# A change to a kernel

A Trainium2 kernel in raw Bass. Each change is traced through the code before it is run; then its result is given, and at the end why.

## The inputs

From the reference program:

~~~python
D_MODEL = 1024
BATCH = 1
SEQ = 1024
DEPTH = 1
DEC_BATCH = 8
DEC_SEQ = 4
PAST_LEN = 4096
PAGE_SIZE = 128
N_META = 16
MIX_WIDTH = D_MODEL
GLA_HEADS = 4
GLA_DV = MIX_WIDTH // 2 // GLA_HEADS
GLA_DK = GLA_DV // 2
GLA_GATE_RANK = 16
GLA_TAU = 16.0
GLA_CHUNK = 64
MLA_HEADS = 8
MLA_DV = MIX_WIDTH // 2 // MLA_HEADS
MLA_NOPE = 64
MLA_ROPE = 32
MLA_Q_LORA = 384
MLA_KV_LORA = 256
MLA_SCALE = (MLA_NOPE + MLA_ROPE) ** -0.5
ROPE_BASE = 10000.0
Q_BLOCK = 128
D_FF = 2816
CONV_W = 3
DN_ALPHA = (2.0 * DEPTH) ** 0.25
DN_BETA = (8.0 * DEPTH) ** -0.25
NORM_EPS = 1e-5
NEG_INF = -1e30
IN_SIZES = (GLA_HEADS * GLA_DK, GLA_HEADS * GLA_DK, GLA_HEADS * GLA_DV, GLA_HEADS * GLA_DV,
            GLA_GATE_RANK, MLA_Q_LORA, MLA_KV_LORA, MLA_ROPE)
IN_OFFSETS = tuple(int(o) for o in np.cumsum(IN_SIZES)[:-1])
IN_COLS = int(sum(IN_SIZES))
V_START = 2 * GLA_HEADS * GLA_DK
V_END = V_START + GLA_HEADS * GLA_DV
kernel_name = 'hymba_gla_mla_deepnorm_step'
~~~

The reference program's inputs, by name, type and shape:

~~~text
x_prompt: float32 [1, 1024, 1024]
x_sample: float32 [8, 4, 1024]
cache_ckv: float32 [320, 128, 256]
cache_krope: float32 [320, 128, 32]
page_table: int32 [8, 32]
state_gla: float32 [8, 4, 64, 128]
state_conv: float32 [8, 2, 2816]
meta_tokens: float32 [16, 1024]
ln_emb_g: float32 [1024]
ln_emb_b: float32 [1024]
w_in: float32 [1024, 2224]
w_gate_up: float32 [16, 256]
b_gate: float32 [256]
gla_norm_g: float32 [128]
mla_q_norm_g: float32 [384]
mla_kv_norm_g: float32 [256]
w_uq: float32 [384, 768]
w_uk: float32 [256, 512]
w_uv: float32 [256, 512]
w_o: float32 [1024, 1024]
ln1_g: float32 [1024]
ln1_b: float32 [1024]
w_ffn_in: float32 [1024, 5632]
conv_w: float32 [3, 2816]
conv_b: float32 [2816]
w_down: float32 [2816, 1024]
ln2_g: float32 [1024]
ln2_b: float32 [1024]
~~~

## The kernel

This version passes the check below. Parts that the changes do not touch are left out, as marked.

~~~python
from contextlib import ExitStack
import numpy as np
import concourse.bass as bass
from concourse import mybir
ALU = mybir.AluOpType
ACT = mybir.ActivationFunctionType
AX = mybir.AxisListType
F32 = mybir.dt.float32
F32R = mybir.dt.float32r
I32 = mybir.dt.int32
P = 128
D = 1024
KC = D // P
SEQ = 1024
N_META = 16
DEC_B, DEC_T = 8, 4
NS = DEC_B * DEC_T
T = NS + N_META + SEQ
ROWS0 = NS + N_META
NT = 1 + SEQ // P
# ... lines 21 to 30 left out
DFF = 2816
FC = DFF // P
# ... lines 33 to 38 left out
NB = ((0, 358), (358, 358), (716, 356))
# ... lines 40 to 47 left out
def shape_constants():
    c = np.zeros((P, C_N), np.float32)
    c[:, C_ID:C_ID + P] = np.eye(P, dtype=np.float32)
    pos = np.concatenate([PAST + np.tile(np.arange(DEC_T), DEC_B), np.arange(N_META + SEQ)]).astype(np.float32)
# ... lines 52 to 70 left out
    seg = np.array([t // DEC_T if t < NS else DEC_B for t in range(ROWS0)])
# ... lines 72 to 80 left out
def build(nc, ins, outs):
    with ExitStack() as ctx:
        base = 16512
        limit = 229344 - base
        def at(name, shape, off, dt=F32):
            n = int(np.prod(shape[1:])) * 4
            assert off + n <= limit, (name, off, n, limit)
            return nc.alloc_sbuf_tensor_at(name, list(shape), dt, offset=base + off)
        def sem(name):
            return ctx.enter_context(nc.semaphore(name))
        ps = ctx.enter_context(nc.psum_tensor("ps", [P, 8, 512], F32))
# ... lines 92 to 101 left out
        E0 = 14688
# ... lines 103 to 105 left out
        hT_hi = at("hT_hi", [P, KC, T], E0, F32R)
        hT_lo = at("hT_lo", [P, KC, T], E0 + 34304, F32R)
        W_AT = (O_RING, O_RING + 16384, O_V + 2048)
        w_raw = [at(f"w_raw{i}", [P, KC, 256], o) for i, o in enumerate(W_AT)]
        w_lo = [at(f"w_lo{i}", [P, KC, 256], o, F32R) for i, o in enumerate(W_AT)]
        w_hi = [at(f"w_hi{i}", [P, KC, 256], o + 8192, F32R) for i, o in enumerate(W_AT)]
# ... lines 112 to 116 left out
        qlat = at("qlat", [P, 2, DEC_B, MH, DEC_T], 5440)
# ... lines 118 to 131 left out
        gain_loaded = sem("gain_loaded")
        x_loaded = [sem(f"x_loaded{i}") for i in range(XS)]
        h_stored = [sem(f"h_stored{i}") for i in range(XS)]
        stats_done = sem("stats_done")
# ... lines 136 to 140 left out
        rstd_done = sem("rstd_done")
# ... lines 142 to 155 left out
        def dve_settle(ins):
            steps["dve"] += 1
            ins.then_inc(dve_step, 1)
            nc.vector.wait_ge(dve_step, steps["dve"])
        def pool_settle(ins):
            steps["pool"] += 1
            ins.then_inc(pool_step, 1)
            nc.gpsimd.wait_ge(pool_step, steps["pool"])
        def act_settle(ins):
            steps["act"] += 1
            ins.then_inc(act_step, 1)
            nc.scalar.wait_ge(act_step, steps["act"])
        def mm3(out, a, b, start, stop):
            (ah, al), (bh, bl) = a, b
            nc.tensor.matmul(out, ah, bh, start=start, stop=False)
            nc.tensor.matmul(out, ah, bl, start=False, stop=False)
            return nc.tensor.matmul(out, al, bh, start=False, stop=stop)
# ... lines 173 to 187 left out
        def load_x(sp, n):
# ... lines 189 to 192 left out
            if i == 0:
                sp.dma_start(xs[n % XS][0:NS, :], ins["x_sample"].rearrange("b t d -> (b t) d")).then_inc(x_loaded[n % XS], 16)
                sp.dma_start(xs[n % XS][NS:ROWS0, :], ins["meta_tokens"]).then_inc(x_loaded[n % XS], 16)
            else:
                sp.dma_start(xs[n % XS][:, :], ins["x_prompt"][0, P * (i - 1):P * i, :]).then_inc(x_loaded[n % XS], 16)
        def x_count(n):
            return 16 * (n // XS + 1) + (16 if AB_TILES[n] == 0 else 0)
        def load_w(sp, s):
# ... lines 201 to 203 left out
            sp.dma_start(w_raw[W_SLOT[s]][:, :, 0:n],
                         ins["w_in"][:, c:c + n].rearrange("(k p) n -> p k n", p=P)).then_inc(w_loaded[W_SLOT[s]], 16)
# ... lines 206 to 214 left out
        def sp_ab(sp):
# ... lines 216 to 221 left out
            sp.dma_start(consts[:, P:C_N], ins["c_f32"][:, P:C_N]).then_inc(const_loaded, 16)
            sp.dma_start(gmask[:, :], ins["c_mask"]).then_inc(const_loaded, 16)
            sp.dma_start(kvg[:, :], ins["mla_kv_norm_g"].rearrange("(a d) -> a d", a=1).broadcast_to((P, KVL))).then_inc(const_loaded, 16)
            for name, src in (("q_norm", ins["mla_q_norm_g"]), ("b_gate", ins["b_gate"]), ("gla_norm", ins["gla_norm_g"]),
                              ("conv_w", ins["conv_w"].rearrange("j f -> (j f)")), ("conv_b", ins["conv_b"])):
                n = src.shape[0] // P
                sp.dma_start(vrow[V_ROWS[name]:V_ROWS[name] + n, :], src.rearrange("(r c) -> r c", c=P)).then_inc(const_loaded, 16)
            sp.dma_start(lane[:, :], ins["c_lane"]).then_inc(const_loaded, 16)
            sp.dma_start(ptab[:, :], ins["page_table"].rearrange("b (s q) -> (b s) q", q=4)).then_inc(const_loaded, 16)
# ... lines 231 to 238 left out
            sp.dma_start(wgu[:, :], ins["w_gate_up"]).then_inc(gla_loaded, 16)
            sp.dma_start(scanm[:, :], ins["c_scan"]).then_inc(gla_loaded, 16)
# ... lines 241 to 252 left out
        def norm_apply(j, n, x, g=lng, b=lnb):
            dve_settle(nc.vector.scalar_tensor_tensor(out=x, in0=x, scalar=stat[0:n, 16 * j + 12:16 * j + 13],
                                                      in1=g[0:n, :], op0=ALU.subtract, op1=ALU.mult))
            return nc.vector.scalar_tensor_tensor(out=x, in0=x, scalar=stat[0:n, 16 * j + 14:16 * j + 15],
                                                  in1=b[0:n, :], op0=ALU.mult, op1=ALU.add)
        def dve_ab(dve):
# ... lines 259 to 267 left out
            for j in range(NT):
# ... lines 269 to 273 left out
                norm_stats(j, n, xs[j % XS][0:n, :]).then_inc(stats_done, 1)
# ... lines 275 to 278 left out
                if j == 0:
                    dve.wait_ge(gain_loaded, 48)
                dve.wait_ge(rstd_done, j + 1)
                norm_apply(j, n, xs[j % XS][0:n, :]).then_inc(h_ready, 1)
            dve.wait_ge(const_loaded, N_CONST)
            nc.vector.tensor_scalar(pagef[:, :, :], ptab[:, :].unsqueeze(2).broadcast_to((DEC_B * N_PAGES // 4, 4, 32)), 32.0, None,
# ... lines 285 to 287 left out
            nc.vector.tensor_scalar(row_at[:, :], ps[:, 1, P:P + DEC_B * N_PAGES // 4], lane[:, 0:1], None, add).then_inc(pages_ready, 1)
# ... lines 289 to 348 left out
        def rstd(pool, j):
            pool.wait_ge(stats_done, j + 1)
            norm_rstd(j, rows(AB_TILES[j])).then_inc(rstd_done, 1)
# ... lines 352 to 376 left out
        def mm_group(pe, g):
# ... lines 378 to 384 left out
            if kind in "qk":
                m, b = what
                c, n = NB[b]
                for k in range(KC):
                    last = mm3(ps[:, bank, 0:n], [x[:, k, P * m:P * m + P] for x in w],
                               [x[:, k, c:c + n] for x in (hT_hi, hT_lo)], k == 0, k == KC - 1)
            else:
                c = col0(what)
                for k in range(KC):
                    last = mm3(ps[:, bank, 0:n], [x[:, k, c:c + P] for x in (hT_hi, hT_lo)],
                               [x[:, k, 0:n] for x in w], k == 0, k == KC - 1)
            last.then_inc(group_done, 1)
        def pe_ab(pe):
            pe.wait_ge(gain_loaded, 48)
# ... lines 399 to 417 left out
            n = DEC_B * N_PAGES // 4
# ... lines 419 to 439 left out
        def gate_logits(pe, j):
            m, b = divmod(j, 3)
            c, n = NB[b]
# ... lines 443 to 448 left out
        def act_ab(act):
            act.dma_start(ident, ins["c_f32"][:, 0:P]).then_inc(gain_loaded, 16)
            for t, name in ((lng, "ln_emb_g"), (lnb, "ln_emb_b")):
                act.dma_start(t[:, :], ins[name].rearrange("(a d) -> a d", a=1).broadcast_to((P, D))).then_inc(gain_loaded, 16)
            def out_group(g):
# ... lines 454 to 461 left out
                if kind in "qk":
                    m, b = what
                    c, n = NB[b]
# ... lines 465 to 526 left out
        def logit_out(act, j):
            m, b = divmod(j, 3)
            c, n = NB[b]
# ... lines 530 to 558 left out
        ptab = at("ptab", [DEC_B * N_PAGES // 4, 4], O_DECAY + 64, I32)
        pagef = at("pagef", [DEC_B * N_PAGES // 4, 4, 32], O_DECAY + 128)
        row_at = at("row_at", [P, DEC_B * N_PAGES // 4], 3520, I32)
# ... lines 562 to 565 left out
        s_in = at("s_in", [P, 2, DEC_B, GV], E0 + 93184)
        vz = [at(f"vz{i}", [ROWS0, 9, 2, GV], o) for i, o in enumerate((E0 + 30016, E0 + 55360))]
        catT = at("catT", [P, KC, T], E0 + 68608)
# ... lines 569 to 571 left out
        qbz = at("qbz", [P, 2, DEC_B, ROWS0], E0 + 14912)
# ... lines 573 to 605 left out
        mult, add, sub = ALU.mult, ALU.add, ALU.subtract
# ... lines 607 to 611 left out
        def sp_c(sp):
            sp.wait_ge(group_done, last_group[7] + 1)
            for m in range(2):
                sp.dma_start(s_in[:, m, :, :], ins["state_gla"][:, 2 * m:2 * m + 2, :, :]
                             .rearrange("b h d e -> (h d) b e")).then_inc(gla_loaded, 16)
        def pe_c(pe):
# ... lines 618 to 645 left out
            def outputs(i):
                r, c0 = rows(i), col0(i)
# ... lines 648 to 651 left out
                for m in range(2):
# ... lines 653 to 656 left out
                    if i == 0:
                        for b in range(DEC_B):
                            for e in range(2):
                                p = GK * e
                                last = nc.tensor.matmul(ps[0:ROWS0, 4 + e, o:o + GV], qbz[p:p + GK, m, b, :],
                                                        s_in[p:p + GK, m, b, :], start=False, stop=b == DEC_B - 1)
                    else:
                        for c in range(2):
                            slot = (2 * (i - 1) + c) % 4
                            for e in range(2):
                                p = GK * e
                                last = nc.tensor.matmul(ps[CH * c:CH * c + CH, 4 + e, o:o + GV],
                                                        qb[p:p + GK, m, c0 + CH * c:c0 + CH * c + CH],
                                                        sst[slot][p:p + GK, m, :], start=False, stop=True)
                last.then_inc(o_done, 1)
            def turn(i):
                r = rows(i)
                pe.wait_ge(og_ready, i + 1)
                if i >= 1:
                    pe.wait_ge(og_out, i)
                for h in range(GH):
                    last = nc.tensor.transpose(ps[:, 7, P * h:P * h + r], ogb[i % 2][0:r, h // 2, h % 2, :],
                                               ident[0:r, 0:r])
                last.then_inc(og_turned, 1)
# ... lines 681 to 698 left out
            for i in range(1, NT + 2):
# ... lines 700 to 709 left out
                if i == 1:
                    turn(0)
                if 1 <= i - 2 < NT:
                    turn(i - 2)
# ... lines 714 to 765 left out
        def dve_c(dve):
# ... lines 767 to 772 left out
            for m in range(2):
                for b in range(DEC_B):
# ... lines 775 to 822 left out
            for m in range(2):
                dve.wait_ge(u_done, m + 1)
                for b in range(DEC_B):
# ... lines 826 to 886 left out
        reach.update({key: tile_of(sum(NB[key[2]])) for key in blocks})
# ... lines 888 to 911 left out
        def sp_d(sp):
            sp.wait_ge(group_done, len(groups))
            sp.dma_start(w_uk[:, :, :], ins["w_uk"].rearrange("(k p) n -> p k n", p=P)).then_inc(mla_loaded, 16)
            sp.wait_ge(u_done, 2)
            sp.dma_start(w_uv_p[:, :, :], ins["w_uv"].rearrange("(k p) n -> p k n", p=P)).then_inc(mla_loaded, 16)
            sp.wait_ge(state_ready, 2)
            sp.wait_ge(state_stored, 32)
            sp.dma_start(w_uq[:, :, :, :], ins["w_uq"].rearrange("(k p) (h d) -> p k h d", p=P, d=QD)).then_inc(mla_loaded, 16)
        def pe_prep(pe):
            pe.wait_ge(og_out, NT)
            pe.wait_ge(mla_loaded, 48)
            for g, key in enumerate(prep):
# ... lines 924 to 947 left out
                elif kind == "kn":
                    out_of_psum(pe, ("ckv", reach[key]))
                    c, n = NB[key[2]]
# ... lines 951 to 966 left out
                elif kind == "qn":
                    pe.wait_ge(uq_scaled, 1)
                    c, n = NB[key[2]]
# ... lines 970 to 981 left out
        def act_prep(act):
# ... lines 983 to 985 left out
            for g, key in enumerate(prep):
# ... lines 987 to 1001 left out
                elif kind in ("kn", "qn"):
                    c, n = NB[key[2]]
# ... lines 1004 to 1011 left out
                else:
                    for c in range(2):
                        last = nc.scalar.activation(qlat[:, c, :, :, :].rearrange("p b h t -> p h b t"),
                                                    ps[:, bank, 256 * c:256 * c + 256]
                                                    .rearrange("p (h b t) -> p h b t", h=MH, b=DEC_B), ACT.Copy)
                last.then_inc(prep_act, 1)
        def dve_prep(dve):
# ... lines 1019 to 1026 left out
            for g, key in enumerate(prep):
# ... lines 1028 to 1038 left out
                elif kind in ("kn", "qn"):
                    c, n = NB[key[2]]
# ... lines 1041 to 1297 left out
        SETS = DEC_B // 4 * N_PAGES // 4
# ... lines 1299 to 1309 left out
        olT = at("olT", [P, 2, DEC_B, MH, DEC_T], E0 + 109056)
# ... lines 1311 to 1329 left out
        wo_hi = at("wo_hi", [P, KC, D], E0, F32R)
        wo_lo = at("wo_lo", [P, KC, D], E0 + 35840, F32R)
        wo_raw = at("wo_raw", [P, KC, D], E0 + 35840)
# ... lines 1333 to 1348 left out
        def load_latents(z):
            for b in range(4):
                nc.gpsimd.indirect_dma_start(ring_c[z % SLOTS][:, b, :, :].rearrange("p j c -> p (j c)"), None,
                                             ins["cache_ckv"].rearrange("n (p j) c -> (n p) (j c)", j=4),
                                             rows_of(z, b)).then_inc(set_loaded[z % SLOTS], 16)
        def load_rotary(z):
            for b in range(4):
                nc.gpsimd.indirect_dma_start(ring_r[z % R_SLOTS][:, b, :], None,
                                             ins["cache_krope"].rearrange("n (p j) c -> (n p) (j c)", j=4),
                                             rows_of(z, b)).then_inc(rope_loaded[z % R_SLOTS], 16)
        def load_wo(h):
            nc.sync.dma_start(wo_raw[:, 4 * h:4 * h + 4, :], ins["w_o"][512 * h:512 * h + 512, :]
                              .rearrange("(k p) n -> p k n", p=P)).then_inc(wo_loaded[h], 16)
        def sp_e(sp):
            sp.wait_ge(prep_done, index[("qn", 3, 2)] + 1)
            sp.dma_start(w_uv[:, :, :], ins["w_uv"].rearrange("(k p) n -> p k n", p=P)).then_inc(mla_loaded, 16)
            sp.dma_start(wide[:, :], ins["c_wide"]).then_inc(mla_loaded, 16)
# ... lines 1366 to 1487 left out
        def act_e(act):
# ... lines 1489 to 1526 left out
                if k < n:
                    exps(k)
            act.wait_ge(spv_done, N_S - 1)
            for h in (1, 0):
                act.wait_ge(wo_loaded[h], 16)
                nc.scalar.activation(wo_hi[:, 4 * h:4 * h + 4, :], wo_raw[:, 4 * h:4 * h + 4, :], ACT.Copy).then_inc(wo_high, 1)
            for g in range(2):
                act.wait_ge(so_turned, g + 1)
                nc.scalar.activation(olT[:, :, 4 * g:4 * g + 4, :, :].rearrange("p c b h t -> p c (b h t)"),
                                     ps[:, 6, 0:256].rearrange("p (c r) -> p c r", c=2), ACT.Copy).then_inc(so_out, 1)
            act.wait_ge(so_turned, 3)
            nc.scalar.activation(catT[:, GH:KC, 0:NS], ps[:, 0, 0:P].rearrange("p (k t) -> p k t", k=4),
                                 ACT.Copy).then_inc(so_out, 1)
        def dve_e(dve):
            dve.wait_ge(o_out, N_JOBS)
            dve.wait_ge(latent_stored, 96)
            def maxes(k):
                g, s, z = s_steps[k]
                dve.wait_ge(ss_done, k + 1)
                n = NS if s is None else 512
                x = ps[:, 4 + k % 2, 0:n]
                m = sst_m[:, k, M_MAX:M_MAX + 1]
                if s is None:
                    dve_settle(nc.vector.tensor_tensor(x, x, consts[:, C_SN + NS * g:C_SN + NS * g + NS], add))
                dve_settle(nc.vector.tensor_reduce(m, x, AX.X, ALU.max))
                if s is not None:
                    dve_settle(nc.vector.tensor_tensor(m, m, sst_m[:, k - 1, M_MAX:M_MAX + 1], ALU.max))
                nc.vector.tensor_scalar(sst_m[:, k, M_NEG:M_NEG + 1], m, -MLA_SCALE, None, mult).then_inc(smax_done, 1)
            def pack_rotary(z):
                dve.wait_ge(rope_loaded[z % R_SLOTS], 64 * (z // R_SLOTS + 1))
                if z >= 2:
                    dve.wait_ge(past_turned, N_TURN * (z - 2) + 5)
                nc.vector.tensor_copy(ring_p[z % 2][:, :, :, :],
                                      ring_r[z % R_SLOTS][:, :, :].rearrange("p b (j r) -> p j b r", j=4)).then_inc(rope_packed, 1)
            def accumulate(k):
                g, s, z = s_steps[k]
                a = sst_m[:, k, M_ALPHA:M_ALPHA + 1]
                dve.wait_ge(sprob_done, k + 1)
                l = sst_m[:, k, M_L:M_L + 1]
                if s is None:
                    last = nc.vector.tensor_copy(l, sst_m[:, k, M_SUM:M_SUM + 1])
                else:
                    last = nc.vector.scalar_tensor_tensor(out=l, in0=sst_m[:, k - 1, M_L:M_L + 1], scalar=a,
                                                          in1=sst_m[:, k, M_SUM:M_SUM + 1], op0=mult, op1=add)
                dve_settle(last)
                dve.wait_ge(spv_done, k + 1)
                o = oacc[g][:, :]
                if s is None:
                    last = nc.vector.tensor_copy(o, ps[:, 7, 0:KVL])
                else:
                    last = nc.vector.scalar_tensor_tensor(out=o, in0=o, scalar=a, in1=ps[:, 7, 0:KVL], op0=mult, op1=add)
                last.then_inc(sacc_done, 1)
                dve.wait_ge(sacc_done, k + 1)
                if s == 7:
                    dve_settle(nc.vector.reciprocal(sst_m[:, k, M_SUM:M_SUM + 1], l))
                    nc.vector.tensor_scalar(o, o, sst_m[:, k, M_SUM:M_SUM + 1], None, mult).then_inc(so_scaled, 1)
            n = len(s_steps)
            for k in range(n + 1):
                if k < n and s_steps[k][1] is not None:
                    z = s_steps[k][2]
                    pack_rotary(z)
                    for m, t in turns(z):
                        if turn_engine(m) == "dve":
                            take_out(dve, nc.vector.tensor_copy, t, z, m).then_inc(past_dve, 1)
                if k >= 1:
                    accumulate(k - 1)
                if k < n:
                    maxes(k)
        cs_hi = [at(f"cs_hi{i}", [P, KC, P], E0 + 102912 + 8192 * i, F32R) for i in range(2)]
        cs_lo = [at(f"cs_lo{i}", [P, KC, P], E0 + 107008 + 8192 * i, F32R) for i in range(2)]
        hr = [at(f"hr{i}", [P, D], E0 + 119296 + 4096 * i) for i in range(2)]
        h1T_hi = at("h1T_hi", [P, KC, T], E0 + 127936, F32R)
        h1T_lo = at("h1T_lo", [P, KC, T], E0 + 162240, F32R)
# ... lines 1600 to 1605 stand in the diff
        h1_ready = sem("h1_ready")
        h1_stored = [sem(f"h1_stored{i}") for i in range(2)]
        h1_turned = sem("h1_turned")
# ... lines 1609 to 1614 stand in the diff
            return rows(F_TILES[i])
        def sp_f(sp):
            sp.wait_ge(ss_done, N_S - 1)
            load_wo(0)
            sp.wait_ge(so_out, 3)
            for t, name in ((lng, "ln1_g"), (lnb, "ln1_b")):
                sp.dma_start(t[:, :], ins[name].rearrange("(a d) -> a d", a=1).broadcast_to((P, D))).then_inc(gain_loaded, 16)
            for i in range(XS):
                sp.wait_ge(h_stored[i], 16 * (3 if i == 0 else 2))
            for i in range(NT):
                if i >= 2:
                    sp.wait_ge(h1_stored[i % 2], 16 * (i // 2))
                    sp.wait_ge(h1_turned, 2 * (i - 1))
                r = frows(i)
                sp.dma_start(hr[i % 2][0:r, :], h_res[fcol(i):fcol(i) + r, :]).then_inc(hr_loaded[i % 2], 16)
        def act_f(act):
            def cat_hi(i):
                if i >= 2:
                    act.wait_ge(mix_done, 2 * (i - 1))
                c = fcol(i)
                nc.scalar.activation(cs_hi[i % 2][:, :, :], catT[:, :, c:c + P], ACT.Copy).then_inc(cat_high, 1)
            def h1_hi(i):
                c, r = fcol(i), frows(i)
                for h in range(2):
                    act.wait_ge(h1_turned, 2 * i + h + 1)
                    nc.scalar.activation(h1T_hi[:, 4 * h:4 * h + 4, c:c + r],
                                         ps[:, 4 + h, :].rearrange("p (k t) -> p k t", k=4)[:, :, 0:r],
                                         ACT.Copy).then_inc(h1_high, 1)
# ... lines 1643 to 1652 stand in the diff
                nc.vector.tensor_tensor(wo_lo[:, 4 * h:4 * h + 4, :], wo_raw[:, 4 * h:4 * h + 4, :],
                                        wo_hi[:, 4 * h:4 * h + 4, :].bitcast(F32), sub).then_inc(wo_split, 1)
            def cat_lo(i):
                c = fcol(i)
                dve.wait_ge(cat_high, i + 1)
                nc.vector.tensor_tensor(cs_lo[i % 2][:, :, :], catT[:, :, c:c + P], cs_hi[i % 2][:, :, :].bitcast(F32),
                                        sub).then_inc(cat_split, 1)
            def h1_lo(i):
                c, r = fcol(i), frows(i)
                for h in range(2):
                    dve.wait_ge(h1_high, 2 * i + h + 1)
# ... lines 1664 to 1688 stand in the diff
                pe.wait_ge(cat_split, i + 1)
                if i >= 2:
# ... lines 1691 to 1697 stand in the diff
                r = frows(i)
                pe.wait_ge(h1_ready, i + 1)
                for h in range(2):
                    if i >= 1:
                        pe.wait_ge(h1_split, 2 * (i - 1) + h + 1)
                    for k in range(4):
# ... lines 1704 to 1715 stand in the diff
                x = hr[i % 2][0:r, :]
                pool.wait_ge(stats_done, NT + i + 1)
                norm_rstd(i, r).then_inc(rstd_done, 1)
                pool.wait_ge(h1_ready, i + 1)
                pool.dma_start(h1_res[fcol(i):fcol(i) + r, :], x).then_inc(h1_stored[i % 2], 16)
        f_raw = [at(f"f_raw{i}", [P, 4, 2, P], E0 + 4096 * i) for i in range(2)]
        f_hi = [at(f"f_hi{i}", [P, 4, 2, P], E0 + 8192 + 8192 * i, F32R) for i in range(2)]
        f_lo = [at(f"f_lo{i}", [P, 4, 2, P], E0 + 12288 + 8192 * i, F32R) for i in range(2)]
        EXT = DEC_B * (DEC_T + 2)
        ext = at("ext", [P, EXT + 2 + N_META + SEQ], E0 + 24576)
# ... lines 1726 to 1732 stand in the diff
        old_turned = sem("old_turned")
        old_out = sem("old_out")
        f_loaded = [sem(f"f_loaded{i}") for i in range(2)]
        f_high = sem("f_high")
        f_split = sem("f_split")
        f_used = sem("f_used")
        a_mm = sem("a_mm")
        ext_zeroed = sem("ext_zeroed")
        ext_old = sem("ext_old")
        ext_ready = sem("ext_ready")
        tap_done = sem("tap_done")
        conv_done = sem("conv_done")
        silu_done = sem("silu_done")
        g_done = sem("g_done")
        new_kept = sem("new_kept")
        def after_chunks(eng, done, c):
            if not (isinstance(c, int) and c == 0):
                eng.wait_ge(done, c)
        def load_unit(sp, c, h):
            w = ins["w_ffn_in"].rearrange("(k p) (u f) -> p k u f", p=P, u=2)
# ... lines 1753 to 1777 stand in the diff
            last.then_inc(old_turned, 1)
            def chunk(c):
                for h in range(2):
                    pe.wait_ge(f_split, 2 * c + (h + 1))
                    for u in range(2):
                        if h == 0:
                            after_chunks(pe, (ext_ready, g_done)[u], c)
                        for b, (c0, n) in enumerate(NB):
                            for k in range(4):
                                last = mm3(ps[:, 3 * u + b, 0:n], [x[h][:, k, u, :] for x in (f_hi, f_lo)],
                                           [x[:, 4 * h + k, c0:c0 + n] for x in (h1T_hi, h1T_lo)],
                                           h == 0 and k == 0, h == 1 and k == 3)
# ... lines 1790 to 1806 stand in the diff
            nc.scalar.activation(flat[:, 192:352], ps[:, 7, 0:160], ACT.Copy).then_inc(old_out, 1)
            act.wait_ge(ext_zeroed, 1)
            def body(c, more):
                if more:
                    act.wait_ge(f_used, 2 * c + 1)
                    high(act, c + 1, 0)
                else:
                    act.wait_ge(f_split, 2 * FC)
                    step_high(act, 0)
                act.wait_ge(a_mm, c + 1)
                after_chunks(act, conv_done, c)
                after_chunks(act, new_kept, c)
                nc.scalar.activation(ext[:, 0:EXT].rearrange("p (b j) -> p b j", b=DEC_B)[:, :, 2:],
                                     ps[:, 0, 0:NS].rearrange("p (b t) -> p b t", b=DEC_B), ACT.Copy)
                nc.scalar.activation(ext[:, EXT + 2:EXT + 2 + 326], ps[:, 0, NS:358], ACT.Copy)
                nc.scalar.activation(ext[:, EXT + 328:EXT + 686], ps[:, 1, 0:358], ACT.Copy)
                nc.scalar.activation(ext[:, EXT + 686:EXT + 1042], ps[:, 2, 0:356], ACT.Copy).then_inc(ext_ready, 1)
                act.wait_ge(ext_ready, c + 1)
                act.wait_ge(ext_old, c + 1)
                after_chunks(act, g_done, c)
                nc.scalar.activation(conv[:, :], ext[:, 2:2 + LC], ACT.Identity, bias=vcol[:, bass.ds(c + V_ROWS["conv_b"], 1)],
                                     scale=vcol[:, bass.ds(c + V_ROWS["conv_w"] + 2 * FC, 1)]).then_inc(tap_done, 1)
                act.wait_ge(conv_done, c + 1)
                nc.scalar.activation(conv[:, :], conv[:, :], ACT.Silu).then_inc(silu_done, 1)
                if more:
                    act.wait_ge(f_used, 2 * c + 2)
                    high(act, c + 1, 1)
            body(0, True)
            with act.Fori(1, FC - 1) as c:
                body(c, True)
            body(FC - 1, False)
        def low(dve, c, h):
            dve.wait_ge(f_high, 2 * c + (h + 1))
# ... lines 1840 to 1847 stand in the diff
                    low(dve, c + 1, 0)
                else:
                    step_low(dve, 0)
                dve.wait_ge(tap_done, c + 1)
                for j in (1, 0):
                    last = nc.vector.scalar_tensor_tensor(out=conv[:, :], in0=ext[:, j:j + LC],
                                                          scalar=vcol[:, bass.ds(c + V_ROWS["conv_w"] + j * FC, 1)],
                                                          in1=conv[:, :], op0=mult, op1=add)
                    if j:
                        last.then_inc(mid_tap, 1)
                        dve.wait_ge(mid_tap, c + 1)
                    else:
                        last.then_inc(conv_done, 1)
                dve.wait_ge(silu_done, c + 1)
                dve.wait_ge(f_used, 2 * c + 2)
                g = gT[:, bass.ds(c, 1), :]
                nc.vector.tensor_tensor(g[:, 0, 0:NS].rearrange("p (b t) -> p b t", b=DEC_B),
                                        conv[:, 0:EXT].rearrange("p (b j) -> p b j", b=DEC_B)[:, :, 0:DEC_T],
                                        ps[:, 3, 0:NS].rearrange("p (b t) -> p b t", b=DEC_B), mult)
                nc.vector.tensor_tensor(g[:, 0, NS:358], conv[:, EXT:EXT + 326], ps[:, 3, NS:358], mult)
                nc.vector.tensor_tensor(g[:, 0, 358:716], conv[:, EXT + 326:EXT + 684], ps[:, 4, 0:358], mult)
                nc.vector.tensor_tensor(g[:, 0, 716:T], conv[:, EXT + 684:EXT + 1040], ps[:, 5, 0:356], mult).then_inc(g_done, 1)
                if more:
                    low(dve, c + 1, 1)
            body(0, True)
            with dve.Fori(1, FC - 1) as c:
                body(c, True)
            body(FC - 1, False)
# ... lines 1876 to 1882 stand in the diff
            def body(c):
                after_chunks(pool, conv_done, c)
                nc.gpsimd.tensor_copy(e[:, :, 0:2], oldT[:, bass.ds(c, 1), :, :].rearrange("p a b j -> p (a b) j")
                                      ).then_inc(ext_old, 1)
                pool.wait_ge(ext_ready, c + 1)
                nc.gpsimd.tensor_copy(newT[:, bass.ds(c, 1), 0:16].rearrange("p a (b j) -> p (a b) j", b=DEC_B), e[:, :, 4:6])
                nc.gpsimd.tensor_copy(newT[:, bass.ds(c, 1), 16:18].rearrange("p a j -> p (a j)"),
                                      ext[:, EXT + 1040:EXT + 1042]).then_inc(new_kept, 1)
            body(0)
            with pool.Fori(1, FC) as c:
                body(c)
        H_GROUPS = ((1, 2, 3), (4, 5, 6), (7, 8))
        PAIRS = ((3, 0, 1), (2, 3, 0), (1, 2))
        DEC_BANK, TURN_BANK = 2, 3
        RAW, SPL = 4, 3
        d_raw = [at(f"d_raw{i}", [P, D], o) for i, o in enumerate((6400, 10496, E0 + 8192, E0 + 12288))]
        d_hi = [at(f"d_hi{i}", [P, D], o, F32R) for i, o in enumerate((E0, E0 + 127936, E0 + 136128))]
        d_lo = [at(f"d_lo{i}", [P, D], o, F32R) for i, o in enumerate((E0 + 4096, E0 + 132032, E0 + 140224))]
        g_hi = [at(f"g_hi{i}", [P, 3 * P], o, F32R) for i, o in enumerate((512, E0 + 16384, E0 + 19456))]
        g_lo = [at(f"g_lo{i}", [P, 3 * P], o, F32R) for i, o in enumerate((4864, E0 + 17920, E0 + 20992))]
        yd = at("yd", [NS, D], E0 + 28672)
        y = [at(f"y{i}", [P, D], E0 + 152512 + 4096 * i) for i in range(6)]
        new_rows = at("new_rows", [18, DFF], E0 + 177088)
        ln2g = at("ln2g", [P, D], E0 + 188352)
        ln2b = at("ln2b", [P, D], E0 + 192448)
        d_loaded = [sem(f"d_loaded{i}") for i in range(RAW)]
        y_loaded = [sem(f"y_loaded{i}") for i in range(4)]
        d_high = sem("d_high")
        d_split = sem("d_split")
        d_used = sem("d_used")
        tile_done = sem("tile_done")
        y_summed = sem("y_summed")
        y_ready = sem("y_ready")
        y_stored = [sem(f"y_stored{i}") for i in range(3)]
        new_turned = sem("new_turned")
        new_out = sem("new_out")
        h_steps = [(g, k) for g in range(3) for k in range(FC)]
        h_tiles = [1, 2, 3, 0, 4, 5, 6, 7, 8]
        FIRST_SUM = (0, 3, 7)
        NK = len(h_steps)
        def yrows(i):
            return NS if i == 0 else P
        def load_d(sp, m):
            k = h_steps[m][1]
            sp.dma_start(d_raw[m % RAW][:, :], ins["w_down"][P * k:P * k + P, :]).then_inc(d_loaded[m % RAW], 16)
        def step_cols(g):
            return col0(H_GROUPS[g][0]), P * len(H_GROUPS[g])
        def step_high(act, m):
            g, k = h_steps[m]
            act.wait_ge(d_loaded[m % RAW], 16 * (m // RAW + 1))
            c, n = step_cols(g)
            nc.scalar.activation(g_hi[m % SPL][:, 0:n], gT[:, k, c:c + n], ACT.Copy)
            nc.scalar.activation(d_hi[m % SPL][:, :], d_raw[m % RAW][:, :], ACT.Copy).then_inc(d_high, 1)
        def step_low(dve, m):
            g, k = h_steps[m]
            dve.wait_ge(d_high, m + 1)
            c, n = step_cols(g)
            nc.vector.tensor_tensor(g_lo[m % SPL][:, 0:n], gT[:, k, c:c + n], g_hi[m % SPL][:, 0:n].bitcast(F32), sub)
            nc.vector.tensor_tensor(d_lo[m % SPL][:, :], d_raw[m % RAW][:, :], d_hi[m % SPL][:, :].bitcast(F32),
                                    sub).then_inc(d_split, 1)
        Y_LOAD_AT = {(0, 4): 0, (0, 6): 1, (0, 8): 2, (1, 4): 3, (1, 6): 4, (1, 8): 5, (1, 12): 6, (2, 4): 7, (2, 6): 8}
        def sp_h(sp):
            sp.wait_ge(f_used, 2 * FC - 1)
            load_d(sp, 2)
            load_d(sp, 3)
            sp.wait_ge(f_used, 2 * FC)
            for t, name in ((ln2g, "ln2_g"), (ln2b, "ln2_b")):
                sp.dma_start(t[:, :], ins[name].rearrange("(a d) -> a d", a=1).broadcast_to((P, D))).then_inc(gain_loaded, 16)
            for m in range(RAW, NK):
                if h_steps[m - RAW][0] == 1:
                    sp.wait_ge(d_used, m - RAW + 1)
                else:
                    sp.wait_ge(d_split, m - RAW + 1)
# ... lines 1956 to 1970 left out
        def act_h(act):
            act.wait_ge(f_used, 2 * FC)
# ... lines 1973 to 1986 left out
        def dve_h(dve):
            def load_wait(j):
                dve.wait_ge(y_loaded[j % 4], 16 * (j // 4 + 1))
            def tile_sum(j, bank, c0=0, n=D):
                x = y[j % 6][:, c0:c0 + n]
                return nc.vector.scalar_tensor_tensor(out=x, in0=x, scalar=ALPHA,
                                                      in1=ps[:, bank:bank + 2, :].rearrange("p b c -> p (b c)")[:, c0:c0 + n],
                                                      op0=mult, op1=add)
# ... lines 1995 to 2000 left out
            def group_sums(g):
                tiles = ([] if g != 1 else [None]) + list(PAIRS[g])
                for t, pair in enumerate(tiles):
# ... lines 2004 to 2009 left out
                    last = decode_sum(j) if pair is None else tile_sum(j, 2 * pair)
                    last.then_inc(y_summed, 1)
            def tile_stats(j):
                dve.wait_ge(y_summed, j + 1)
                r = yrows(h_tiles[j])
                norm_stats(j, r, y[j % 6][0:r, :]).then_inc(stats_done, 1)
            def tile_norm(j):
                r = yrows(h_tiles[j])
                dve.wait_ge(rstd_done, 2 * NT + j + 1)
                norm_apply(j, r, y[j % 6][0:r, :], ln2g, ln2b).then_inc(y_ready, 1)
            dve.wait_ge(f_used, 2 * FC)
            dve.wait_ge(new_kept, FC)
            for m in range(1, NK):
# ... lines 2023 to 2027 left out
                if k == 1:
                    group_sums(g - 1)
                    dve.wait_ge(gain_loaded, 112)
                if 2 <= k < 2 + n:
                    tile_stats(FIRST_SUM[g - 1] + k - 2)
                if 3 <= k < 3 + n:
                    tile_norm(FIRST_SUM[g - 1] + k - 3)
            dve.wait_ge(tile_done, 6)
            load_wait(7)
            tile_sum(7, 2 * PAIRS[2][0]).then_inc(y_summed, 1)
            tile_stats(7)
            tile_norm(7)
# ... lines 2040 to 2042 left out
            for h in range(2):
                dve.wait_ge(tile_done, 7 + h)
                dve_settle(tile_sum(8, 2 * PAIRS[2][1], 512 * h, 512))
                last = nc.vector.bn_stats(st[:, h, :], x[:, 512 * h:512 * h + 512])
            dve_settle(last)
            nc.vector.bn_aggr(stat[:, 140:142], stat[:, 128:140]).then_inc(stats_done, 1)
            tile_norm(8)
        def pe_h(pe):
            def tile(m, t):
                g, k = h_steps[m]
                b = 2 * PAIRS[g][t]
                for h in range(2):
                    last = mm3(ps[:, b + h, :], [x[m % SPL][:, P * t:P * t + P] for x in (g_hi, g_lo)],
# ... lines 2056 to 2103 left out
        def pool_h(pool):
            for j, i in enumerate(h_tiles):
                r = yrows(i)
                x = y[j % 6][0:r, :]
                pool.wait_ge(stats_done, 2 * NT + j + 1)
                norm_rstd(j, r).then_inc(rstd_done, 1)
# ... lines 2110 to 2180 left out
_INS = ["x_prompt", "x_sample", "cache_ckv", "cache_krope", "page_table", "state_gla", "state_conv", "meta_tokens",
        "ln_emb_g", "ln_emb_b", "w_in", "w_gate_up", "b_gate", "gla_norm_g", "mla_q_norm_g", "mla_kv_norm_g",
        "w_uq", "w_uk", "w_uv", "w_o", "ln1_g", "ln1_b", "w_ffn_in", "conv_w", "conv_b", "w_down", "ln2_g", "ln2_b"]
_OUTS = {"y_prompt": (1, SEQ, D), "y_sample": (DEC_B, DEC_T, D), "ckv_prompt": (1, N_META + SEQ, KVL),
         "krope_prompt": (1, N_META + SEQ, ROPE), "gla_prompt": (1, GH, GK, GV), "conv_prompt": (1, 2, DFF),
         "ckv_sample": (DEC_B, DEC_T, KVL), "krope_sample": (DEC_B, DEC_T, ROPE),
         "gla_sample": (DEC_B, GH, GK, GV), "conv_sample": (DEC_B, 2, DFF)}
def kernel(**inputs):
# ... lines 2189 to 2195 left out
    ins = {n[3:]: nc.dram_tensor(n, a.shape, _mybir.dt.from_np(a.dtype), kind="ExternalInput").ap()
           for n, a in arrays.items()}
    outs = {n: nc.dram_tensor(f"out_{n}", s, F32, kind="ExternalOutput").ap() for n, s in _OUTS.items()}
    build(nc, ins, outs)
    r = _run(nc, [arrays], core_ids=[0])
    return tuple(r.results[0][f"out_{n}"] for n in _OUTS)
~~~

## The check

Each version is built for the chip and then run in the instruction-level simulator with its race detector on. The run must end, and the outputs must be finite and agree with the reference within bounds. A version can fail by a data race, a semaphore race, a deadlock, NaN or inf, wrong values, a read of memory that it has not written, or a refusal by the build. The simulator fills memory that was never written with NaN and refuses most reads of bytes that still belong to an earlier tile. The race detector takes semaphore waits and drains, with what follows from them, as order. Queue order serves between TensorE's matmuls and transposes, except in the row-tile case below; on another engine it does not order a compute instruction's write after an earlier compute instruction's read, whatever the distance. It also counts as data races, when nothing orders them, two engines on one PSUM bank and 32-partition quadrant, reads included; two matmuls from different row tiles of one tiling mode into one bank and quadrant; and two Pool instructions in which different Q7 cores both read or both write the same 16 partitions, the cores being counted from each operand's start partition. A wait on an engine's compute instruction covers its earlier compute instructions. Most reads of SBUF or PSUM bytes last written under another tensor's name are refused, padding included.

## Change 1, to the kernel above

~~~diff
--- before.py
+++ after.py
@@ -1600,6 +1600,7 @@
         h1_res = nc.dram_tensor("h1_res", (T, D), F32, kind="Internal").ap()
         hr_loaded = [sem(f"hr_loaded{i}") for i in range(2)]
         wo_split = sem("wo_split")
+        wo_read = sem("wo_read")
         cat_high = sem("cat_high")
         cat_split = sem("cat_split")
         mix_done = sem("mix_done")
@@ -1609,6 +1610,8 @@
         h1_high = sem("h1_high")
         h1_split = sem("h1_split")
         F_TILES = list(range(1, NT)) + [0]
+        def mix_bank(i):
+            return 2 * (i % 2) if i < NT - 1 else 6
         def fcol(i):
             return col0(F_TILES[i])
         def frows(i):
@@ -1643,10 +1646,15 @@
             act.wait_ge(so_out, 3)
             cat_hi(0)
             cat_hi(1)
-            for i in range(NT):
-                if i + 2 < NT:
-                    cat_hi(i + 2)
+            for i in range(NT - 2):
+                cat_hi(i + 2)
                 h1_hi(i)
+            act.wait_ge(wo_read, 2)
+            high(act, 0, 0)
+            act.wait_ge(wo_read, 3)
+            high(act, 0, 1)
+            h1_hi(NT - 2)
+            h1_hi(NT - 1)
         def dve_f(dve):
             for h in (1, 0):
                 dve.wait_ge(wo_high, 2 - h)
@@ -1664,25 +1672,35 @@
                     nc.vector.tensor_tensor(h1T_lo[:, 4 * h:4 * h + 4, c:c + r],
                                             ps[:, 4 + h, :].rearrange("p (k t) -> p k t", k=4)[:, :, 0:r],
                                             h1T_hi[:, 4 * h:4 * h + 4, c:c + r].bitcast(F32), sub).then_inc(h1_split, 1)
-            cat_lo(0)
-            cat_lo(1)
-            dve.wait_ge(gain_loaded, 80)
-            for i in range(NT):
+            def tile_sum(i):
                 r = frows(i)
                 x = hr[i % 2][0:r, :]
                 dve.wait_ge(mix_done, 2 * (i + 1))
                 dve.wait_ge(hr_loaded[i % 2], 16 * (i // 2 + 1))
-                b = 2 * (i % 2)
+                b = mix_bank(i)
                 dve_settle(nc.vector.scalar_tensor_tensor(out=x, in0=x, scalar=ALPHA,
                                                           in1=ps[0:r, b:b + 2, :].rearrange("p b c -> p (b c)"),
                                                           op0=mult, op1=add))
                 norm_stats(i, r, x).then_inc(stats_done, 1)
+            def tile_norm(i):
+                r = frows(i)
+                dve.wait_ge(rstd_done, NT + i + 1)
+                norm_apply(i, r, hr[i % 2][0:r, :]).then_inc(h1_ready, 1)
+            cat_lo(0)
+            cat_lo(1)
+            dve.wait_ge(gain_loaded, 80)
+            for i in range(NT - 1):
+                tile_sum(i)
                 if i + 2 < NT:
                     cat_lo(i + 2)
-                dve.wait_ge(rstd_done, NT + i + 1)
-                norm_apply(i, r, x).then_inc(h1_ready, 1)
+                tile_norm(i)
                 if i >= 1:
                     h1_lo(i - 1)
+            low(dve, 0, 0)
+            low(dve, 0, 1)
+            tile_sum(NT - 1)
+            h1_lo(NT - 2)
+            tile_norm(NT - 1)
             h1_lo(NT - 1)
         def pe_f(pe):
             def mix(i):
@@ -1691,7 +1709,7 @@
                     pe.wait_ge(stats_done, NT + i - 1)
                 for h in range(2):
                     for k in range(KC):
-                        last = mm3(ps[:, 2 * (i % 2) + h, :], [x[i % 2][:, k, :] for x in (cs_hi, cs_lo)],
+                        last = mm3(ps[:, mix_bank(i) + h, :], [x[i % 2][:, k, :] for x in (cs_hi, cs_lo)],
                                    [x[:, k, 512 * h:512 * h + 512] for x in (wo_hi, wo_lo)], k == 0, k == KC - 1)
                     last.then_inc(mix_done, 1)
             def turn(i):
@@ -1704,12 +1722,30 @@
                         last = nc.tensor.transpose(ps[:, 4 + h, P * k:P * k + r],
                                                    hr[i % 2][0:r, P * (4 * h + k):P * (4 * h + k) + P], ident[0:r, 0:r])
                     last.then_inc(h1_turned, 1)
+            def last_mix():
+                i = NT - 1
+                pe.wait_ge(cat_split, NT)
+                for k in range(KC):
+                    for h in range(2):
+                        last = mm3(ps[:, mix_bank(i) + h, :], [x[i % 2][:, k, :] for x in (cs_hi, cs_lo)],
+                                   [x[:, k, 512 * h:512 * h + 512] for x in (wo_hi, wo_lo)], k == 0, k == KC - 1)
+                        if k == KC - 1:
+                            last.then_inc(mix_done, 1)
+                    if k in (1, 3, 5):
+                        last.then_inc(wo_read, 1)
             pe.wait_ge(wo_split, 2)
-            for i in range(NT + 1):
-                if i < NT:
-                    mix(i)
-                if i >= 1:
-                    turn(i - 1)
+            mix(0)
+            for i in range(1, NT - 1):
+                mix(i)
+                turn(i - 1)
+            last_mix()
+            turn(NT - 2)
+            up_part(pe, 0, 1, 0)
+            up_part(pe, 0, 1, 1)
+            pe.wait_ge(h1_split, 2 * (NT - 1))
+            up_part(pe, 0, 2, 0)
+            turn(NT - 1)
+            up_part(pe, 0, 2, 1)
         def pool_f(pool):
             for i in range(NT):
                 r = frows(i)
@@ -1726,7 +1762,7 @@
         LC = EXT + N_META + SEQ
         conv = at("conv", [P, LC], E0 + 28960)
         gT = at("gT", [P, FC, T], E0 + 33600)
-        old_rows = at("old_rows", [2 * DEC_B, DFF], E0 + 33600 + 19 * 4288)
+        old_rows = at("old_rows", [2 * DEC_B, DFF], E0 + 68608)
         oldT = at("oldT", [P, FC, DEC_B, 2], 2496)
         newT = at("newT", [P, FC, 18], E0 + 196544)
         old_loaded = sem("old_loaded")
@@ -1753,25 +1789,32 @@
             for u in range(2):
                 sp.dma_start(f_raw[h][:, :, u, :], w[:, 4 * h:4 * h + 4, u, bass.ds(c * P, P)]).then_inc(f_loaded[h], 16)
         def sp_g(sp):
-            sp.wait_ge(mix_done, 2 * NT)
-            sp.wait_ge(stats_done, 2 * NT)
+            sp.wait_ge(cat_split, NT)
+            sp.dma_start(old_rows[:, :], ins["state_conv"].rearrange("b j f -> (b j) f")).then_inc(old_loaded, 16)
+            sp.wait_ge(wo_read, 1)
             load_unit(sp, 0, 0)
             load_unit(sp, 0, 1)
-            sp.wait_ge(h1_turned, 2 * NT)
-            for i in range(2):
-                sp.wait_ge(h1_stored[i], 16 * (5 - i))
-            sp.dma_start(old_rows[:, :], ins["state_conv"].rearrange("b j f -> (b j) f")).then_inc(old_loaded, 16)
             with sp.Fori(0, FC - 1) as c:
                 for h in range(2):
                     sp.wait_ge(f_split, 2 * c + (h + 1))
                     load_unit(sp, c + 1, h)
+            sp.wait_ge(h1_turned, 2 * NT)
             for m in range(2):
                 load_d(sp, m)
+        def up_part(pe, u, b, h):
+            if u == 0 and b == 1:
+                pe.wait_ge(f_split, h + 1)
+            c0, n = NB[b]
+            for k in range(4):
+                last = mm3(ps[:, 3 * u + b, 0:n], [x[h][:, k, u, :] for x in (f_hi, f_lo)],
+                           [x[:, 4 * h + k, c0:c0 + n] for x in (h1T_hi, h1T_lo)],
+                           h == 0 and k == 0, h == 1 and k == 3)
+            return last
         def pe_g(pe):
             for j in range(6):
                 if j == 0:
                     pe.wait_ge(old_loaded, 16)
-                    pe.wait_ge(h1_split, 2 * NT)
+                    pe.wait_ge(stats_done, 2 * NT)
                 for c in range(4 * j, min(4 * j + 4, FC)):
                     last = nc.tensor.transpose(ps[:, 6 + j // 3, 64 * (j % 3) + 16 * (c % 4):64 * (j % 3) + 16 * (c % 4) + 16],
                                                old_rows[:, P * c:P * c + P], ident[0:16, 0:16])
@@ -1790,17 +1833,20 @@
                         if h == 1 and u == 0:
                             last.then_inc(a_mm, 1)
                     last.then_inc(f_used, 1)
-            chunk(0)
+            pe.wait_ge(h1_split, 2 * NT)
+            for u, b in ((0, 0), (1, 1), (1, 2), (1, 0)):
+                last = up_part(pe, u, b, 0)
+            last.then_inc(f_used, 1)
+            up_part(pe, 0, 0, 1).then_inc(a_mm, 1)
+            for b in range(3):
+                last = up_part(pe, 1, b, 1)
+            last.then_inc(f_used, 1)
             with pe.Fori(1, FC) as c:
                 chunk(c)
         def high(act, c, h):
             act.wait_ge(f_loaded[h], 32 * c + 32)
             nc.scalar.activation(f_hi[h][:, :, :, :], f_raw[h][:, :, :, :], ACT.Copy).then_inc(f_high, 1)
         def act_g(act):
-            act.wait_ge(wo_split, 2)
-            act.wait_ge(mix_done, 2 * NT)
-            high(act, 0, 0)
-            high(act, 0, 1)
             act.wait_ge(old_turned, 1)
             flat = oldT[:, :, :, :].rearrange("p c b j -> p (c b j)")
             nc.scalar.activation(flat[:, 0:192], ps[:, 6, 0:192], ACT.Copy)
@@ -1840,8 +1886,6 @@
             nc.vector.tensor_tensor(f_lo[h][:, :, :, :], f_raw[h][:, :, :, :], f_hi[h][:, :, :, :].bitcast(F32),
                                     sub).then_inc(f_split, 1)
         def dve_g(dve):
-            low(dve, 0, 0)
-            low(dve, 0, 1)
             dve.wait_ge(h1_turned, 2 * NT)
             def body(c, more):
                 if more:
@@ -1876,7 +1920,6 @@
         mid_tap = sem("mid_tap")
         def pool_g(pool):
             pool.wait_ge(mix_done, 2 * NT)
-            pool.wait_ge(wo_split, 2)
             nc.gpsimd.memset(ext[:, EXT:EXT + 2], 0.0).then_inc(ext_zeroed, 1)
             pool.wait_ge(old_out, 1)
             e = ext[:, 0:EXT].rearrange("p (b j) -> p b j", b=DEC_B)
~~~

### Trace

1. Hunks in order.
 - `wo_read` semaphore added.
 - `mix_bank(i)` added: banks 0/1 or 2/3 for i<8, banks 6/7 for i=8.
 - ACT phase F: unit 0 `high` calls move ahead of `h1_hi(7)` and `h1_hi(8)`.
 - DVE phase F: split into `tile_sum` and `tile_norm`; `low(dve, 0, *)` moves ahead of `tile_sum(8)`.
 - PE `mix` uses `mix_bank`; `last_mix` runs k outermost and increments `wo_read`; `up_part` calls are added.
 - `old_rows` moves from E0+115072 to E0+68608.
 - `sp_g`: waits on `mix_done`, `stats_done` and both `h1_stored` removed; `cat_split` and `wo_read` added; the `h1_turned` wait moves below the loop.
 - `pe_g`: the `h1_split` wait ahead of the transposes becomes `stats_done`; chunk 0 is unrolled.
 - `act_g`, `dve_g`, `pool_g`: moved calls and redundant waits removed.

2. Does `last_mix` free the bytes soon enough? `wo_hi` row k is E0+4096k. After k=1 bytes 0..8191 are read: `f_raw0` is 0..4095 and `f_raw1` 4096..8191, loaded after `wo_read` 1. After k=3 bytes to 16383 are read: `f_hi0` and `f_lo0` lie at 8192..16383, and ACT waits for 2. After k=5 bytes to 24575 are read: `f_hi1` and `f_lo1`, behind `wo_read` 3. The increment sits on the h=1 matmul, and TensorE matmuls complete in order. DVE's reads of `wo_hi` precede `wo_split` 2, which PE awaits. `f_lo` is written after `f_high`. This closes on `if k in (1, 3, 5)`.

3. Is `old_rows` safe? It takes 2816*4 = 11264 bytes, E0+68608..79871, inside `catT` (68608..102911). `cat_split` 9 follows `cat_lo(8)`, which follows `cat_high` 9, so every `catT` reader has ended. The mixes read `cs_hi` and `cs_lo`, not `catT`. PE transposes it after `old_loaded`. The gT rows over it are c=8..10, and their writes wait `f_used` of 18 or more, after the transposes. Closed.

4. Is there a cycle? SP loads `hr` for i=8 after `h1_turned` 14 (turn(6), run after mix(7)) and `h1_stored[0]` 64. ACT at loop i=6 does `cat_hi(8)` on `mix_done` 14, then `h1_hi(6)`, then waits `wo_read` 2 and 3. `last_mix` needs only `cat_split` 9, given at DVE i=6. DVE finishes i=7 with `h1_lo(6)` on `h1_high` 14, then `low` on `f_high`. PE turn(7) needs `h1_ready` 8 and `h1_split` 13/14, both given by then. `up_part(pe, 0, 1, 0)` needs `f_split` 1, which depends on `wo_read`, already passed. DVE `tile_sum(8)` needs `mix_done` 18; `h1_lo(7)` needs `h1_high` 16 after turn(7); `tile_norm(8)` lets turn(8) go. No cycle appears.

5. Are `h1T` columns ready? NB[1] is columns 358..715, reaching prompt tile 6 (688..815), F index 5; turn(7) waited `h1_split` 14, which covers index 6. NB[2] is 716..1071, needing index 7, and PE waits `h1_split` 16. NB[0] needs tile 0 and runs after 18. Closed.

6. PSUM banks. Bank 1 was last used by mix 6, read by `tile_sum(6)`, before `h1_ready` 8. Bank 2 held mix 7, read by `tile_sum(7)`, before the same value. Banks 6/7 under `last_mix`: bank 6's readers on ACT precede `cat_high` 1 and DVE's bank 7 readers precede `wo_split`. PE overwrites 6/7 with transposes only after `stats_done` 18, which follows `tile_sum(8)`'s read. Banks 4/5 are rewritten by unit 0's u=1 matmuls after `h1_split` 18. Each bank's accumulation opens once, at h=0,k=0, with no other write in it before h=1 ends. Closed.

7. Counts. The unrolled unit gives `f_used` 2 and `a_mm` 1, as `chunk(0)` did; `a_mm` lands after banks 0, 1 and 2 have both halves. `f_used` 1 comes after every h=0 read. `f_loaded`, `f_high` and `f_split` totals are unchanged. `pool_g` keeps `mix_done` 18, and mixes began only after `wo_split` 2, so the dropped wait is implied. `load_d(0)` and `load_d(1)` follow `h1_turned` 18, so the last `norm_apply` has read its gains.

8. What else did the removed `h1_stored` waits order? Pool issues `pool.dma_start(h1_res[fcol(i):fcol(i) + r, :], x).then_inc(h1_stored[i % 2], 16)`. Stores i=0,2,4,6,8 read `hr[0]` and bring `h1_stored[0]` to 80; i=1,3,5,7 read `hr[1]` and bring `h1_stored[1]` to 64. The remaining phase F waits are `16 * (i // 2)`: 48 on semaphore 1 at i=7 and 64 on semaphore 0 at i=8. Stores 7 and 8 are therefore awaited by neither. The removed lines waited for exactly 80 and 64.

9. Who next writes the `hr` bytes? `hr[0]` is E0+119296..123391 and `hr[1]` is 123392..127487. `gT` row c starts at E0+33600+4288c. Row 19 is 115072..119359, overlapping `hr[0]` by 64 bytes; row 20 is 119360..123647; row 21 is 123648..127935. DVE writes them in `body(c)` with `g = gT[:, bass.ds(c, 1), :]`. Row 20 covers nearly all of `hr[0]`, which store 8 reads on 48 partitions, and the first 256 bytes of `hr[1]`, which store 7 reads.

10. Could another chain cover stores 7 and 8? Before that write DVE waits `tap_done`, `silu_done` and `f_used`. These lead to ACT, PE, `f_loaded`, `old_loaded`, and Pool's `ext_old`, `ext_zeroed` and `new_kept`. Formerly `old_loaded` carried the fact, because SP waited for both stores before issuing that DMA. Now SP's path is `cat_split`, `wo_read` and `f_split`. Pool's later copies follow the issue of the DMA, not its completion; the Trainium skill's page "DMA: Bandwidth & Descriptors" says the ordering a kernel author has is the full completion semaphore. `h1_turned` covers PE's reads of `hr`, not the DMA's.

11. Could `sp_h`'s omitted lines order it? They come after `sp.wait_ge(f_used, 2 * FC)`, that is 44. Row 19's product needs only `f_used` 40 and row 20's 42, and nothing makes DVE wait for `sp_h` there. A wait in those lines could protect the later reload of `h1_res`, but not these writes. Whether that reload is also exposed is not shown.

12. Weighing. Slots, banks, column readiness and counts close. The write of `gT` rows 19..21 over `hr` is unordered against the Pool queue stores 7 and 8. The long delay makes damaged values improbable, yet no semaphore chain orders read and write on any schedule. The forecast is a data race in SBUF, with a possible second one on `h1_res`.

Verdict before the run: it fails with a data race (chance of passing: 9 in 100).

### Result

The version failed with a data race.

~~~text
RaceCondition: Single-core race (core 0)
WRITE(gT_192) without proper synchronization with prior op READ(hr0_180) that updates h1_stored0 to 80, but this WRITE only waited on h1_stored0 >= 64. The prior op is SDMA packets on SWDGE queue 0 (qPoolDynamic) engines 0,1,2,3,4,5,6,7,8,9,10,11,12,13,14,15 (#154 on engine 0).
Prior Instruction I-13068 :  PL DMACopy wait:S[h1_ready]>=9 out=[dt.float32@h1_res_set:[[1024, 48], [1, 1024]]] in=[dt.float32@hr0_180_set:[[1024, 48], [1, 1024]]] queue=qPoolDynamic mode=Copy oob_is_err=True cce_op=AluOpType.bypass single_packet=False ant_dge_precooked=False  update:S[h1_stored0]+=16
Current Instruction I-4364 : DVE TensorTensor out=[dt.float32@gT_192_set:R[DVE_tmp_4369][[23584, 128], [1, 356]]] in=[dt.float32@conv_191_set+732:[[1088, 128], [1, 356]], dt.float32@ps_set+2560:[[4096, 128], [1, 356]]] op=AluOpType.mult  update:S[g_done]++1
~~~

## Trying a fix

Steps 8 to 10 found this: `hr0_180` is `hr[0]`, still read by the 48-partition store behind `h1_ready` 9; `gT_192` is DVE's product. The store brings `h1_stored0` to 80, while DVE's chain carries only 64. DVE must learn 80, and 64 on semaphore 1, before `body`.

~~~diff
--- before.py
+++ after.py
@@ -1887,4 +1887,6 @@
                                     sub).then_inc(f_split, 1)
         def dve_g(dve):
+            for i in range(2):
+                dve.wait_ge(h1_stored[i], 16 * (5 - i))
             dve.wait_ge(h1_turned, 2 * NT)
             def body(c, more):
~~~

Five stores on semaphore 0 and four on semaphore 1 give 80 and 64, so both `hr` buffers are read before any `gT` write. Store 8 needs only `h1_ready` 9, already given by DVE, so no cycle arises. `f_split` 3 and later carry both facts to SP, ordering a later `h1_res` reload too. The remaining risk is a fault hidden past row 19, likely small, in the down projection's left-out lines. Chance of passing: 90 in 100.

The patched version passed the check.

The run confirms that counts 80 and 64 on DVE close the reported race, with no cycle and nothing hidden behind it; the patched version was not run on a chip. It cures the fault and keeps the early loads. DVE's unit 0 products and unit 1 splits no longer overlap stores 7 and 8, though only rows 19 to 21 need them finished. Pool could wait instead, ahead of its first `ext_old` copy, which `tap_done` carries to DVE.

## Why change 1 failed

An engine's write over the source bytes of a DMA needs an order after that DMA, and the skill page "DMA: Bandwidth & Descriptors" gives the full completion count as the order that a kernel author has. Before the change, SP waited for both final counts ahead of the `old_rows` load, and PE's `old_loaded` wait carried them on to DVE. A chip has no order there either, so the hazard is real, though about twenty units of work make actual damage unlikely.

The trace in hindsight. Steps 8 to 10 decided it, and they hold on a recount. The message confirms store 8; store 7 against rows 20 and 21 lacks an order in the same way, though no message reported it. Step 7's remark on the gains rests on the left-out addresses of `lng` and `lnb`. The possible second race on `h1_res` in steps 11 and 12 rests on left-out lines of `sp_h`. In the patched version SP learns both counts through `f_split` 3 and later, ahead of everything in `sp_h`, and the run reported no such race.

To carry over. When a change removes or moves a wait on a DMA store's completion, find every later engine write over the store's source bytes and every later access that depends on its destination, and check that some chain still carries the count that includes this store to it, not just the count of the previous store.
